# A change to a kernel

A Trainium2 kernel in raw Bass for eight cores. Each change is traced through the code before it is run; then its result is given, and at the end why.

## The inputs

From the reference program:

~~~python
D_MODEL = 1024
BATCH = 8
SEQ = 2048
DEPTH = 1
DEC_BATCH = 128
DEC_SEQ = 4
PAST_LEN = 16384
PAGE_SIZE = 128
N_META = 16
MIX_WIDTH = D_MODEL
POOL_WIDTH = MIX_WIDTH // 2
POOL_WINDOWS = (2, 4, 8, 16)
POOL_GROUPS = len(POOL_WINDOWS)
POOL_GC = POOL_WIDTH // POOL_GROUPS
POOL_CTX = max(POOL_WINDOWS) - 1
MLSTM_WIDTH = MIX_WIDTH - POOL_WIDTH
N_HEADS = 4
HEAD_DIM = MLSTM_WIDTH // N_HEADS
CHUNK = 64
D_FF = 4 * D_MODEL
EPS = 1e-6
IN_COLS = POOL_WIDTH + 4 * MLSTM_WIDTH + 2 * N_HEADS
kernel_name = "hymba_pool_mlstm_decoder_step"
def setup_inputs(seed: int = 0) -> dict:
    key = jax.random.key(seed)
    ks = jax.random.split(key, 20)
    f32 = jnp.float32
    nrm = lambda k, s, sc: jax.random.normal(k, s, f32) * sc
    b_forget = jnp.linspace(3.0, 6.0, N_HEADS)[None, :] + nrm(ks[9], (DEPTH, N_HEADS), 0.1)
    b_input = nrm(ks[10], (DEPTH, N_HEADS), 0.1)
    return {
        'x_prompt': nrm(ks[0], (BATCH, SEQ, D_MODEL), 1.0),
        'x_sample': nrm(ks[1], (DEC_BATCH, DEC_SEQ, D_MODEL), 1.0),
        'state_pool': nrm(ks[2], (DEPTH, DEC_BATCH, POOL_CTX, POOL_WIDTH), 1.0),
        'state_C': nrm(ks[3], (DEPTH, DEC_BATCH, N_HEADS, HEAD_DIM, HEAD_DIM), 0.3),
        'state_n': nrm(ks[4], (DEPTH, DEC_BATCH, N_HEADS, HEAD_DIM), 0.3),
        'state_m': nrm(ks[5], (DEPTH, DEC_BATCH, N_HEADS), 0.5),
        'meta_tokens': nrm(ks[6], (N_META, D_MODEL), 1.0),
        'norm1': 1.0 + nrm(ks[7], (DEPTH, D_MODEL), 0.05),
        'w_in': nrm(ks[8], (DEPTH, D_MODEL, IN_COLS), D_MODEL ** -0.5),
        'b_gate': jnp.concatenate([b_input, b_forget], axis=-1),
        'w_pool': nrm(ks[11], (DEPTH, POOL_GROUPS, POOL_GC, POOL_GC), POOL_GC ** -0.5),
        'pool_scale': 1.0 + nrm(ks[12], (DEPTH, POOL_WIDTH), 0.1),
        'head_gain': 1.0 + nrm(ks[13], (DEPTH, N_HEADS, HEAD_DIM), 0.05),
        'w_out': nrm(ks[14], (DEPTH, MIX_WIDTH, D_MODEL), MIX_WIDTH ** -0.5),
        'norm2': 1.0 + nrm(ks[15], (DEPTH, D_MODEL), 0.05),
        'w_up': nrm(ks[16], (DEPTH, D_MODEL, D_FF), D_MODEL ** -0.5),
        'w_down': nrm(ks[17], (DEPTH, D_FF, D_MODEL), D_FF ** -0.5),
        'norm_f': 1.0 + nrm(ks[18], (D_MODEL,), 0.05),
    }
~~~

## The kernel

This version passes the check below. Parts that the changes do not touch are left out, as marked.

~~~python
import numpy as np
import concourse.bass as bass
import concourse.mybir as mybir
from contextlib import ExitStack
from concourse.bass_utils import run_bass_kernel_spmd
F32 = mybir.dt.float32
BF16 = mybir.dt.bfloat16
ALU = mybir.AluOpType
AF = mybir.ActivationFunctionType
NCORES = 8
D = 1024
SEQ = 2048
NT = 16
# ... lines 14 to 18 left out
SAMP = 'S'
A_SEQ = [('g', SAMP), ('k', SAMP), ('g', 0), ('k', 0), ('g', 1), ('k', 1), ('v', SAMP), ('v', 0), ('v', 1),
         ('q', SAMP), ('q', 0), ('q', 1), ('u', SAMP), ('u', 0), ('u', 1), ('o', SAMP), ('o', 0), ('o', 1)]
M_SEQ = [('cl', SAMP), ('rb', SAMP), ('ds', SAMP), ('cl', 0), ('rb', 0), ('c01', SAMP), ('c23', SAMP), ('qk', SAMP), ('n1', SAMP),
         ('den', SAMP)]
EARLY = 4
T0_SEQ = [('xn', SAMP), ('xn', 0), ('xn', 1), ('xn', 2)]
# ... lines 26 to 45 stand in the diff
N1 = {k: n for n, k in enumerate(T1_SEQ)}
G_SAMP = ['TT', 'LF', 'FF', 'F0', 'F1', 'F2', 'F3', 'AA', 'MM', 'M0', 'M1', 'M2', 'M3', 'A3', 'MR3', 'MRm', 'L3', 'Lm',
          'WSA', 'MNEG', 'ms']
G_TILE = ['TT', 'LF', 'FF', 'AA', 'MM', 'AAr', 'MR', 'WSA', 'MNEG']
# ... lines 50 to 53 left out
SD = {w: n + 1 for n, w in enumerate(['wsm0', 'wsm1', 'wsm2', 'wsm3', 'kwm', 'kws', 'qss', 'n1a', 'pr0', 'pr1', 'pr2', 'pr3',
                                      'dn', 'zs0', 'zs1', 'zs2', 'zs3', 'd1', 'd2', 'd3', 'r2', 's1', 's3',
                                      'mh0', 'mh1', 'mh2', 'mh3'])}
PSET = {w: n + 1 for n, w in enumerate(['id0', 'ident_bf', 'wg0', 'wga', 'wgb', 'idf0', 'ident_f', 'zeros4', 'mc0', 'mc1', 'mc2',
                                        'maskb', 'ones_bf', 'ones_f', 'vtS', 'vt0', 'vt'])}
DOWN = [14, 15] + list(range(8)) + [SAMP] + list(range(8, 14))
def ev(t):
    return 1 if t == SAMP else t + 2
PLACES = ('g', 'u', 'k', 'mh', 'out', 'tr', 'x2')
FILL = {}
# ... lines 64 to 75 stand in the diff
    for _p in PLACES:
        M_FIRST[(_t, _p)] = _m
        _m += FILL[_t][_p]
M_SEAM = _m
# ... lines 80 to 89 left out
    if i < 56:
        return 2 * i + 2
    return UP_SAMP + i - 55
def x_loads(n):
# ... lines 94 to 100 stand in the diff
    def din(name, shape):
        return nc.dram_tensor(name, list(shape), F32, kind="ExternalInput").ap()
    def dout(name, shape):
        return nc.dram_tensor(name, list(shape), F32, kind="ExternalOutput").ap()
# ... lines 105 to 119 left out
    with ExitStack() as es:
        base = [((nc.sbuf_base + 63) // 64) * 64]
        top = 229344
        off = {}
        def sb(name, shape, dt=F32, at=None):
            n = 1
            for s in shape[1:]:
                n *= s
            size = n * (4 if dt == F32 else 2)
            o = base[0] if at is None else at
            t = nc.alloc_sbuf_tensor_at(name, list(shape), dt, offset=o, align_bytes=2 if dt == BF16 else 4)
            if at is None:
                base[0] = o + ((size + 31) // 32) * 32
            assert o + size <= top, (name, o + size)
            off[name] = o
            return t
# ... lines 136 to 139 left out
        def S(name):
            if name not in sems:
                sems[name] = es.enter_context(nc.semaphore("s_" + name))
            return sems[name]
# ... lines 144 to 149 left out
        ident_bf = sb("ident_bf", [128, 128], BF16); ident_f = sb("ident_f", [128, 128])
# ... lines 151 to 156 left out
        stat = sb("stat", [128, 12]); st1, st2, stf = stat[:, 0:2], stat[:, 2:4], [stat[:, 4 + 4 * i:8 + 4 * i] for i in range(2)]
        xn2T = [sb("xn2T%d" % i, [128, 8, 256], BF16) for i in range(2)]
        rr = [sb("rr%d" % i, [128, 512]) for i in range(2)]
        ast = [sb("ast%d" % i, [128, 2, 4, 128], BF16) for i in range(2)]
# ... lines 161 to 167 stand in the diff
        qT = [sb("qT%d" % i, [128, 4, 128], BF16) for i in range(2)]
        kT = [sb("kT%d" % i, [128, 4, 128], BF16) for i in range(2)]
        vt = [sb("vt%d" % i, [128, 4, 130], BF16) for i in range(2)]
        og = [sb("og%d" % i, [128, 512]) for i in range(2)]
# ... lines 172 to 177 left out
        xn = sb("xn", [128, D], BF16)
        mixT = sb("mixT", [128, 8, 128], BF16)
        FM = [sb("FM%d" % i, [4, 2, 128]) for i in range(2)]
# ... lines 181 to 184 left out
        numS = sb("numS", [128, 4, 129]); Cf = sb("Cf", [128, 4, 129]); Cb = [sb("Cb%d" % i, [128, 4, 130], BF16) for i in range(2)]
# ... lines 186 to 206 left out
        def a_bank(w, t):
            return PA[NA[(w, t)] % 2]
        def m_bank(w, t):
            return PM[NM[(w, t)] % 2]
        def h4(ap):
            return ap.rearrange("p (h t) -> p h t", h=4)
        def x_of(t):
            return xnTs if t == SAMP else xnT[t % 2]
        def rows_in(t):
            return rowsS if t == SAMP or (t < EARLY and t % 2) else rowsP
# ... lines 217 to 223 stand in the diff
            def free_a(w, t):
                n = NA[(w, t)]
                if n >= 2:
                    te.wait_ge(S('a%d_drained' % (n % 2)), n // 2)
            def filled_a(ins, w, t):
                ins.then_inc(S('a%d_filled' % (NA[(w, t)] % 2)), 1)
            def free_m(w, t):
                n = NM[(w, t)]
                if n >= 2:
                    te.wait_ge(S('m%d_drained' % (n % 2)), n // 2)
            def filled_m(ins, w, t):
                ins.then_inc(S('m%d_filled' % (NM[(w, t)] % 2)), 1)
            def xn_tr(w, t, n):
                c = N0[(w, t)]
                te.wait_ge(S('t0_drained'), c)
                te.wait_ge(S('xn_ready'), c + 1)
                for k in range(8):
                    ins = te.transpose(out=T0[:, k * 128:k * 128 + n], in_=xn[0:n, k * 128:(k + 1) * 128], identity=ident_bf[0:n, 0:n])
                ins.then_inc(S('t0_filled'), 1)
            def gates(t):
                n, X = width(t), x_of(t)
                free_a('g', t)
                te.wait_ge(S('t0_drained'), N0[('xn', t)] + 1)
                for k in range(8):
                    ins = te.matmul(a_bank('g', t)[:, 0:n], lhsT=wg[:, k, :], rhs=X[:, k, 0:n], start=k == 0, stop=k == 7)
                filled_a(ins, 'g', t)
            def fm(w, t):
                n, X, b = width(t), x_of(t), a_bank(w, t)
                if w == 'q' and t == SAMP:
                    n = 64
                free_a(w, t)
                te.wait_ge(S('w_in_' + w), 16)
                for c in range(4):
                    for k in range(8):
                        ins = te.matmul(b[:, c * 128:c * 128 + n], lhsT=INPROJ[w][:, k, c * 128:(c + 1) * 128], rhs=X[:, k, 0:n],
                                        start=k == 0, stop=k == 7)
                filled_a(ins, w, t)
# ... lines 261 to 269 left out
            def up(m):
# ... lines 271 to 273 left out
                if m < UP_SAMP or m >= UP_P7:
                    g, c = pair_block(m)
                    te.wait_ge(S('w_up%d' % (c // 2)), 16)
                    te.wait_ge(S('t0_drained'), N0[('x2', 2 * g + 1)] + 1)
# ... lines 278 to 282 left out
                else:
                    te.wait_ge(S('t0_drained'), N0[('x2', SAMP)] + 1)
# ... lines 285 to 290 left out
            def fill(t, place):
                for m in range(M_FIRST[(t, place)], M_FIRST[(t, place)] + FILL[t][place]):
                    up(m)
            def scores(t):
# ... lines 295 to 302 left out
                te.wait_ge(S('t1_drained'), N1[('kT', t)])
                for h in range(4):
                    ins = te.transpose(out=T1[:, h * 128:(h + 1) * 128], in_=kT[t % 2][:, h, :], identity=ident_bf[:])
                ins.then_inc(S('t1_filled'), 1)
            def numerators(t):
                n = NM[('qk', t)]
                te.wait_ge(S('m%d_drained' % (n % 2)), n // 2 + 1)
                n = NA[('v', t)]
                te.wait_ge(S('a%d_drained' % (n % 2)), n // 2 + 1)
                te.wait_ge(S('qs_ready'), t + 1)
                te.wait_ge(S('cb_ready'), t + 1)
                for w, h0 in (('n01', 0), ('n23', 2)):
                    free_m(w, t)
                    for h in (h0, h0 + 1):
                        o_ = m_bank(w, t)[:, (h - h0) * 129:(h - h0 + 1) * 129]
                        te.matmul(o_, lhsT=Pt[:, h, :], rhs=vt[t % 2][:, h, 0:129], start=True, stop=False)
                        ins = te.matmul(o_, lhsT=qs[t % 2][:, h, :], rhs=Cb[t % 2][:, h, 0:129], start=False, stop=True)
                    filled_m(ins, w, t)
            def state(t):
                if t == SAMP:
                    te.wait_ge(S('samp'), SD['kwm'])
# ... lines 324 to 348 left out
            def pool_mm(t):
                n = 64 if t == SAMP else 128
                Z = Zs if t == SAMP else zt[t % 2]
                free_a('pool', t)
                if t == SAMP:
                    te.wait_ge(S('samp'), SD['zs3'])
                else:
                    te.wait_ge(S('zt_ready'), t + 1)
                te.wait_ge(S('w_pool'), 16)
                for g in range(4):
                    ins = te.matmul(a_bank('pool', t)[:, g * 128:g * 128 + n], lhsT=w_pool_sb[:, g, :], rhs=Z[:, g, 0:n])
                filled_a(ins, 'pool', t)
            def mixh_tr(t):
                n = 64 if t == SAMP else 128
                te.wait_ge(S('t1_drained'), N1[('mh', t)])
                if t == SAMP:
                    te.wait_ge(S('samp'), SD['mh3'])
                else:
                    te.wait_ge(S('mixh_ready'), t + 1)
                for h in range(4):
                    ins = te.transpose(out=T1[:, h * 128:h * 128 + n], in_=mixh[0:n, h * 128:(h + 1) * 128], identity=ident_bf[0:n, 0:n])
                ins.then_inc(S('t1_filled'), 1)
            def out_proj(t):
                n = 64 if t == SAMP else 128
                te.wait_ge(S('t1_drained'), N1[('mh', t)] + 1)
# ... lines 374 to 392 left out
            te.wait_ge(S('pset'), PSET['ident_bf'])
            xn_tr('xn', SAMP, 80)
            xn_tr('xn', 0, 128)
            te.wait_ge(S('pset'), PSET['wgb'])
# ... lines 397 to 403 left out
            te.wait_ge(S('a%d_drained' % (NA[('k', SAMP)] % 2)), NA[('k', SAMP)] // 2 + 1)
            for h in range(4):
                ins = te.transpose(out=T1[0:80, h * 128:(h + 1) * 128], in_=kTs[:, h, :], identity=ident_bf[:])
            ins.then_inc(S('t1_filled'), 1)
# ... lines 408 to 433 left out
            te.wait_ge(S('samp'), SD['kws'])
            te.wait_ge(S('pset'), PSET['maskb'])
            for h in range(4):
                ins = te.matmul(m_bank('n1', SAMP)[:, h * 16:h * 16 + 16], lhsT=kws[:, h, :], rhs=maskb[:, :])
            filled_m(ins, 'n1', SAMP)
            free_m('den', SAMP)
            te.wait_ge(S('samp'), SD['pr3'])
            n = NM[('qk', SAMP)]
            te.wait_ge(S('m%d_drained' % (n % 2)), n // 2 + 1)
            for h in range(4):
                te.matmul(m_bank('den', SAMP)[0:64, h:h + 1], lhsT=prodn[:, h, :], rhs=ones_f[:, :])
            for h in range(4):
                ins = te.matmul(m_bank('den', SAMP)[0:64, 4 + h:5 + h], lhsT=PtS[:, h, :], rhs=ones_bf[:, :])
            filled_m(ins, 'den', SAMP)
            tm('o', SAMP)
# ... lines 449 to 476 stand in the diff
                pool_mm(t)
                mixh_tr(t)
                if n < NT:
                    tm('o', n)
# ... lines 481 to 509 stand in the diff
                for jj in range(2):
                    j = 2 * e + jj
                    te.wait_ge(S('kz_ready'), j + 1)
                    if j >= 2:
                        te.wait_ge(S('cs_drained'), j - 1)
                    for h in range(4):
                        ins = te.matmul(PS[j % 2][:, h * 128:(h + 1) * 128], lhsT=kz[j % 2][:, h, :], rhs=vtS[0:64, h, 0:128])
                    ins.then_inc(S('cs_filled'), 1)
            for n in range(17):
# ... lines 519 to 521 left out
                for half in range(2):
# ... lines 523 to 535 left out
                    ins.then_inc(S('d_filled'), 1)
# ... lines 537 to 542 left out
        def act_program():
            def A(out, in_, func, **kw):
                return se.activation(out=out, in_=in_, func=func, **kw)
# ... lines 546 to 552 left out
            def a_filled(w, t):
                n = NA[(w, t)]
                se.wait_ge(S('a%d_filled' % (n % 2)), n // 2 + 1)
            def a_drained(ins, w, t):
                ins.then_inc(S('a%d_drained' % (NA[(w, t)] % 2)), 1)
            def m_filled(w, t):
                n = NM[(w, t)]
                se.wait_ge(S('m%d_filled' % (n % 2)), n // 2 + 1)
            def m_drained(ins, w, t):
                ins.then_inc(S('m%d_drained' % (NM[(w, t)] % 2)), 1)
            def norm(x_, st_, n, c):
# ... lines 564 to 568 left out
                after_own(A(xn[0:n, :], x_, AF.Copy, scale=st_[0:n, 1:2])).then_inc(S('xn_ready'), 1)
# ... lines 570 to 572 left out
            def norm2(t):
                i, n = (16, 64) if t == SAMP else (t, 128)
                c = NA[('out1', t)]
                se.wait_ge(S('a%d_drained' % (c % 2)), c // 2 + 1)
                norm(xt[i % 4][0:n, :], st2, n, N0[('x2', t)])
            def softplus(t):
# ... lines 579 to 582 left out
                after_own(A(g_[32:36, 1, 0:n], g_[32:36, 1, 0:n], AF.Ln, bias=1.0)).then_inc(S('softplus'), 1)
            def gate_exps(t):
# ... lines 585 to 588 left out
                A(rows[:, WS_, 0:n], rows[:, WS_, 0:n], AF.Exp).then_inc(S('gate_exps'), 1)
            def relu(m):
# ... lines 591 to 593 left out
                A(rr[m % 2][:], PU[m % 2][:], AF.Relu).then_inc(S('rr_full'), 1)
            def fill(t, place):
                for m in range(M_FIRST[(t, place)], M_FIRST[(t, place)] + FILL[t][place]):
                    relu(m)
            def u_evict(t):
# ... lines 599 to 601 left out
                a_drained(A(utile[t % 2][:, :, 15:143], h4(a_bank('u', t)[:]), AF.Copy), 'u', t)
            def q_evict(t):
                a_filled('q', t)
                if t >= 2:
                    n = NM[('c01', t - 2)]
                    se.wait_ge(S('m%d_filled' % (n % 2)), n // 2 + 1)
                    se.wait_ge(S('qs_ready'), t - 1)
                a_drained(A(qT[t % 2][:], h4(a_bank('q', t)[:]), AF.Copy, scale=QSC), 'q', t)
            def v_evict(t):
                a_filled('v', t)
                se.wait_ge(S('pset'), PSET['vt'])
                if t >= 2:
                    n = NM[('c23', t - 2)]
                    se.wait_ge(S('m%d_filled' % (n % 2)), n // 2 + 1)
                a_drained(A(vt[t % 2][:, :, 0:128], h4(a_bank('v', t)[:]), AF.Copy), 'v', t)
            def o_exp(t):
# ... lines 618 to 620 left out
                if t != SAMP and t >= 2:
                    se.wait_ge(S('mixh_ready'), t - 1)
                a_drained(A(o_[0:n, :], a_bank('o', t)[0:n, :], AF.Exp, scale=-1.0), 'o', t)
            def o_gate(t):
# ... lines 625 to 629 left out
                after_own(A(o_[0:n, :], o_[0:n, :], AF.Exp, scale=-1.0)).then_inc(S('og_raw'), 1)
            def decays(t):
# ... lines 632 to 636 left out
                else:
                    se.wait_ge(S('rb'), 16 * (t - EARLY + 1))
                    se.wait_ge(S('cl%d' % (t % 3)), 16 * ((t - EARLY) // 3 + 1))
# ... lines 640 to 645 left out
                if t < EARLY:
                    if t >= 1:
                        se.wait_ge(S('qs_ready'), t)
                    own(A(RB[:], h4(m_bank('rb', t)[:]), AF.Exp, scale=-1.0))
                    seen = own.n
                    for h in range(4):
                        ins = A(Dt[:, h, :], m_bank('rb', t)[:, h * 128:(h + 1) * 128], AF.Exp, scale=-1.0, bias=c[:, h:h + 1])
                    m_drained(ins, 'rb', t)
                    A(dec[t % 2][:], RB[:, :, 127], AF.Copy)._wait_ge(S('act'), seen).then_inc(S('inter'), 1)
                else:
                    for h in range(4):
                        ins = A(Dt[:, h, :], RB[:, h, :], AF.Exp, scale=-1.0, bias=c[:, h:h + 1])
                    ins.then_inc(S('dt_exp'), 1)
                    own(A(RB[:], RB[:], AF.Exp, scale=-1.0)._wait_ge(S('dt_exp'), t - EARLY + 1))
                    after_own(A(dec[t % 2][:], RB[:, :, 127], AF.Copy)).then_inc(S('inter'), 1)
# ... lines 661 to 676 stand in the diff
                    se.wait_ge(S('samp'), SD['s1'])
                else:
                    se.wait_ge(S('tail'), 6 * t + 5)
                own(A(W[0:n, 8:12], W[0:n, 4:8], AF.Ln, scale=1.0 / 128, bias=EPS))
                after_own(A(W[0:n, 8:12], W[0:n, 8:12], AF.Exp, scale=-0.5)).then_inc(S('hrstd'), 1)
            def cb(t):
                n = NM[('c23', t - 1 if t else SAMP)]
                se.wait_ge(S('m%d_drained' % (n % 2)), n // 2 + 1)
                A(Cb[t % 2][:, :, 0:129], Cf[:], AF.Copy).then_inc(S('cb_ready'), 1)
            def mixt(t):
                n = 64 if t == SAMP else 128
                i = 16 if t == SAMP else t
                se.wait_ge(S('t1_filled'), N1[('mh', t)] + 1)
                if i >= 1:
                    c = NA[('out1', before(t))]
                    se.wait_ge(S('a%d_filled' % (c % 2)), c // 2 + 1)
                A(mixT[:, 4:8, 0:n], h4(T1[:, 0:512])[:, :, 0:n], AF.Copy).then_inc(S('t1_drained'), 1)
# ... lines 694 to 704 left out
            a_drained(A(vtS[:, :, 0:128], h4(a_bank('v', SAMP)[0:80, :]), AF.Copy), 'v', SAMP)
            v_evict(0)
            se.wait_ge(S('gate'), NG[('MR3', SAMP)])
            A(decr[:, :], rowsS[:, MR_, 0:64].rearrange("h (j t) -> h j t", t=4)[:, :, 3], AF.Exp, scale=-1.0).then_inc(S('decr'), 1)
# ... lines 709 to 711 left out
            a_drained(A(qTs[:], h4(a_bank('q', SAMP)[:])[:, :, 0:64], AF.Copy, scale=QSC), 'q', SAMP)
# ... lines 713 to 717 left out
            A(RBs[:], bS[:, :, 0:64], AF.Exp, scale=-1.0).then_inc(S('inters'), 1)
            for h in range(4):
                ins = A(Dts[:, h, :], bS[0:64, h, 0:64], AF.Exp, scale=-1.0, bias=colS[0:64, h:h + 1])
            m_drained(ins, 'rb', SAMP)
# ... lines 722 to 724 left out
            se.wait_ge(S('samp'), SD['kws'])
            A(ktm[:], h4(T1[0:80, 0:512]), AF.Copy).then_inc(S('t1_drained'), 1)
# ... lines 727 to 732 left out
            for g in range(4):
                ins = A(Us4[:, g, :, 15:19], uS[:, g, 0:64].rearrange("p (j t) -> p j t", t=4), AF.Copy)
            ins.then_inc(S('us_ready'), 1)
            a_drained(A(utile[0][:, :, 0:15], uS[:, :, 65:80], AF.Copy), 'u', SAMP)
# ... lines 737 to 742 left out
            norm1(2)
            o_gate(1)
            o_gate(SAMP)
# ... lines 746 to 762 stand in the diff
                    q_evict(n)
                if t < NT - 1:
                    cb(t + 1)
                if n < NT:
# ... lines 767 to 794 stand in the diff
                i = n + 2
                rows_ = 64 if DOWN[n] == SAMP else 128
                s_ = stf[n % 2]
# ... lines 798 to 800 left out
                own(A(junk[0:rows_, :], xt[i % 4][0:rows_, :], AF.Square, accum_out=s_[0:rows_, 0:1]))
                own(after_own(A(s_[0:rows_, 1:2], s_[0:rows_, 0:1], AF.Ln, scale=1.0 / D, bias=EPS)))
                after_own(A(s_[0:rows_, 1:2], s_[0:rows_, 1:2], AF.Exp, scale=-0.5)).then_inc(S('frstd'), 1)
        def dve_program():
# ... lines 805 to 809 left out
            def samp(ins, w):
                ins.then_inc(S('samp'), 1)
                samp.n += 1
                assert samp.n == SD[w], w
# ... lines 814 to 818 left out
            def tt(out, a, b, op):
                return ve.tensor_tensor(out=out, in0=a, in1=b, op=op)
            def ts(out, a, s1, op):
                return ve.tensor_scalar(out=out, in0=a, scalar1=s1, scalar2=None, op0=op)
            def stt(out, a, s, b, op0, op1):
                return ve.scalar_tensor_tensor(out=out, in0=a, scalar=s, in1=b, op0=op0, op1=op1)
# ... lines 825 to 830 left out
            def after_samp(ins):
                ins._wait_ge(S('samp'), samp.n)
                return ins
            def a_filled(w, t):
                n = NA[(w, t)]
                ve.wait_ge(S('a%d_filled' % (n % 2)), n // 2 + 1)
            def a_drained(ins, w, t):
                ins.then_inc(S('a%d_drained' % (NA[(w, t)] % 2)), 1)
            def m_filled(w, t):
                n = NM[(w, t)]
                ve.wait_ge(S('m%d_filled' % (n % 2)), n // 2 + 1)
            def m_drained(ins, w, t):
                ins.then_inc(S('m%d_drained' % (NM[(w, t)] % 2)), 1)
# ... lines 844 to 846 left out
            def xnt(t):
                n, X = width(t), x_of(t)
                ve.wait_ge(S('t0_filled'), N0[('xn', t)] + 1)
                if t == SAMP:
                    ve.wait_ge(S('small_in'), 16)
                elif t >= 2:
                    c = NA[('o', t - 2)]
                    ve.wait_ge(S('a%d_filled' % (c % 2)), c // 2 + 1)
                tt(X[:, :, 0:n], T0.rearrange("p (k t) -> p k t", k=8)[:, :, 0:n], gcol1.unsqueeze(2).to_broadcast([128, 8, n]),
                   ALU.mult).then_inc(S('t0_drained'), 1)
            def xn2t(t):
                n = 64 if t == SAMP else 128
                ve.wait_ge(S('t0_filled'), N0[('x2', t)] + 1)
                if t == SAMP:
                    o_ = xn2Ts[:, :, :]
                else:
                    o_ = xn2T[(t // 2) % 2][:, :, (t % 2) * 128:(t % 2 + 1) * 128]
                    if t >= 4:
                        ve.wait_ge(S('u_filled'), 16 * (t // 2 - 1))
                tt(o_, T0.rearrange("p (k t) -> p k t", k=8)[:, :, 0:n], gcol2.unsqueeze(2).to_broadcast([128, 8, n]),
                   ALU.mult).then_inc(S('t0_drained'), 1)
            def gate_in(t):
# ... lines 869 to 871 left out
                a_drained(ts(g_[:, 0, 0:n], a_bank('g', t)[0:36, 0:n], bcol[:, 0:1], ALU.add), 'g', t)
# ... lines 873 to 875 left out
            def gate_samp():
                n = 80
                rows, fm = rowsS, FM[1]
                ve.wait_ge(S('softplus'), 1)
                gate(stt(rows[:, LF_, 0:n], gxS[32:36, 0, 0:n], 0.0, gxS[32:36, 1, 0:n], ALU.min, ALU.subtract), 'LF', SAMP)
                ve.wait_ge(S('pset'), PSET['zeros4'])
# ... lines 882 to 905 left out
            def gate_rows(t):
                rows, g_, fm, pf = rows_in(t), gx[t % 2], FM[t % 2], FM[1 - t % 2]
# ... lines 908 to 979 left out
            def fill(t, place):
                for m in range(M_FIRST[(t, place)], M_FIRST[(t, place)] + FILL[t][place]):
                    square(m)
            def cf(t):
# ... lines 984 to 989 left out
                for w, h0 in (('c01', 0), ('c23', 2)):
# ... lines 991 to 994 left out
                    m_drained(ins, w, t)
            def den(t):
                W, d = colW[t % 2], numS[:, :, 128]
# ... lines 998 to 1002 left out
            def head_scale(t):
                W = colW[t % 2]
                ve.wait_ge(S('ssq'), ssq_of(t))
                tail(after_tail(tt(W[:, 4:8], W[:, 4:8], W[:, 12:16], ALU.mult)))
            def mix_heads(t):
                W = colW[t % 2]
                ve.wait_ge(S('hrstd'), ssq_of(t))
                tail(tt(W[:, 8:12], W[:, 8:12], W[:, 0:4], ALU.mult))
                ve.wait_ge(S('og_ready'), t + 1 if t < 2 else t + 2)
                if t >= 1:
                    ve.wait_ge(S('t1_filled'), N1[('mh', before(t))] + 1)
                ve.wait_ge(S('tail'), tail.n)
                for h in range(4):
                    hc = slice(h * 128, (h + 1) * 128)
                    ins = stt(mixh[:, hc], numS[:, h, 0:128], W[:, 8 + h:9 + h], og[t % 2][:, hc], ALU.mult, ALU.mult)
                ins.then_inc(S('mixh_ready'), 1)
            def pool_z(t):
# ... lines 1020 to 1026 left out
                stt(Z[:, 3, :], Wb[:, 2, 15:143], 0.0625, U[:, 3, 15:143], ALU.mult, ALU.subtract).then_inc(S('zt_ready'), 1)
            def pool_mix(t):
                n = 64 if t == SAMP else 128
                a_filled('pool', t)
                i = 16 if t == SAMP else t
                if i >= 1:
                    a_filled('out1', before(t))
                a_drained(tt(mixT[:, 0:4, 0:n], h4(a_bank('pool', t)[:])[:, :, 0:n], pscol.unsqueeze(2).to_broadcast([128, 4, n]), ALU.mult),
                          'pool', t)
            def out_add(t, half):
                i, n = (16, 64) if t == SAMP else (t, 128)
                w = 'out%d' % half
                x_ = xt[i % 4][0:n, half * 512:(half + 1) * 512]
                a_filled(w, t)
                if t == SAMP:
                    ve.wait_ge(S('x0'), 16 * 5)
                a_drained(tt(x_, x_, a_bank(w, t)[0:n, :], ALU.add), w, t)
# ... lines 1044 to 1055 left out
            m_drained(ve.tensor_copy(out=colS[:], in_=m_bank('cl', SAMP)[0:80, 0:12]), 'cl', SAMP)
            m_drained_wait('cl', SAMP)
            ve.wait_ge(S('pset'), PSET['mc2'])
            for h in range(4):
                samp(ts(wsm[:, :, h], maskcols[:, :], colS[:, 8 + h:9 + h], ALU.mult), 'wsm%d' % h)
            ve.wait_ge(S('t1_filled'), N1[('kT', SAMP)] + 1)
# ... lines 1062 to 1065 left out
            m_drained(ve.tensor_copy(out=decS[:], in_=m_bank('ds', SAMP)[:, 0:64].rearrange("p (h j) -> p h j", h=4)), 'ds', SAMP)
            columns(0)
            gate_rows(1)
            for w, h0 in (('c01', 0), ('c23', 2)):
                m_filled(w, SAMP)
                m_drained(ve.tensor_copy(out=Cf[:, h0:h0 + 2, :], in_=m_bank(w, SAMP)[:, 0:258].rearrange("p (h t) -> p h t", h=2)), w, SAMP)
            m_filled('qk', SAMP)
            ve.wait_ge(S('dts_ready'), 2)
            m_drained(tt(PtS[:], h4(m_bank('qk', SAMP)[:])[0:64, :, 0:64], Dts[:], ALU.mult), 'qk', SAMP)
# ... lines 1075 to 1081 left out
            ve.wait_ge(S('samp'), SD['qss'])
            for i in range(4):
                samp(tt(prodn[:].rearrange("p h (j t) -> p h j t", t=4)[:, :, :, i], qss[:].rearrange("p h (j t) -> p h j t", t=4)[:, :, :, i],
                        n0v, ALU.mult), 'pr%d' % i)
            m_filled('n1', SAMP)
            m_drained(after_samp(tt(n1s[:], n1s[:], m_bank('n1', SAMP)[:, 0:64].rearrange("p (h j) -> p h j", h=4), ALU.add)), 'n1', SAMP)
            m_filled('den', SAMP)
            m_drained(ve.tensor_copy(out=den8[:], in_=m_bank('den', SAMP)[0:64, 0:8]), 'den', SAMP)
            m_drained_wait('den', SAMP)
            samp(tt(colSw[:, 16:20], den8[:, 0:4], den8[:, 4:8], ALU.add), 'dn')
            pool_z(0)
            ve.wait_ge(S('us_sums'), 1)
            U4, Ua4, Ub4 = [b[:].rearrange("p (g j) i -> p g j i", j=16) for b in (Us, Usa, Usb)]
            for g, src in enumerate((Ua4[:, 0], Ub4[:, 0], Ua4[:, 2], Ub4[:, 2])):
# ... lines 1096 to 1129 stand in the diff
                fill(t, 'mh')
# ... lines 1131 to 1164 stand in the diff
                C_ = C0f[e % 3]
                ve.wait_ge(S('c0f%d' % (e % 3)), 16 * (e // 3 + 1))
                for jj in range(2):
                    j = 2 * e + jj
                    ve.wait_ge(S('cs_filled'), j + 1)
                    for h in range(4):
                        ins = stt(C_[:, jj * 4 + h, :], C_[:, jj * 4 + h, :], decS[:, h, j:j + 1], PS[j % 2][:, h * 128:(h + 1) * 128],
                                  ALU.mult, ALU.add)
                    ins.then_inc(S('cs_drained'), 1)
            for n in range(17):
# ... lines 1175 to 1179 left out
                for half in range(2):
                    d = 2 * n + half
                    xh = x_[:, half * 512:(half + 1) * 512]
                    ve.wait_ge(S('d_filled'), d + 1)
                    tt(xh, xh, PS[2 + d % 4][0:rows_, :], ALU.add).then_inc(S('d_drained'), 1)
# ... lines 1185 to 1187 left out
                stt(x_, x_, stf[n % 2][0:rows_, 1:2], gfB[0:rows_, :], ALU.mult, ALU.mult).then_inc(S('y_ready'), 1)
                if 2 <= n < 10:
                    sample_state(n - 2)
        def pool_program():
            def pset(ins, w):
                ins.then_inc(S('pset'), 1)
# ... lines 1194 to 1196 left out
            def after_pset(ins):
                ins._wait_ge(S('pset'), pset.n)
# ... lines 1199 to 1201 left out
            def tt(out, a, b, op):
                return ge.tensor_tensor(out=out, in0=a, in1=b, op=op)
# ... lines 1204 to 1207 left out
            def window_sums(t):
# ... lines 1209 to 1217 left out
                tt(Wa[:, :, 1:143], U[:, :, 1:143], U[:, :, 0:142], ALU.add).then_inc(S('sums'), 1)
                tt(Wb[:, :, 3:143], Wa[:, 1:4, 3:143], Wa[:, 1:4, 1:141], ALU.add)._wait_ge(S('sums'), 3 * t + 1).then_inc(S('sums'), 1)
                tt(Wa[:, 2:4, 7:143], Wb[:, 1:3, 7:143], Wb[:, 1:3, 3:139], ALU.add)._wait_ge(S('sums'), 3 * t + 2).then_inc(S('sums'), 1)
                tt(Wb[:, 2, 15:143], Wa[:, 3, 15:143], Wa[:, 3, 7:135], ALU.add)._wait_ge(S('sums'), 3 * t + 3).then_inc(S('win_sums'), 1)
# ... lines 1222 to 1227 left out
            def mask(t):
# ... lines 1229 to 1231 left out
                else:
                    ge.wait_ge(S('dt_exp'), t - EARLY + 1)
                keep(Dt[:], [[0, 4], [1, 128]], ALU.is_ge, 0, -1).then_inc(S('dt_ready'), 1)
            def queries(t):
# ... lines 1236 to 1238 left out
                if t >= 2:
                    n = NM[('n23', t - 2)]
                    ge.wait_ge(S('m%d_filled' % (n % 2)), n // 2 + 1)
                tt(qs[t % 2][:], qT[t % 2][:], RB[:], ALU.mult).then_inc(S('qs_ready'), 1)
            def head_gains(t, count):
# ... lines 1244 to 1246 left out
                tt(o_[0:n, :], o_[0:n, :], hgB[0:n, :], ALU.mult).then_inc(S('og_ready'), 1)
# ... lines 1248 to 1562 left out
~~~

## The check

Each version is built for the chip and then run in the instruction-level simulator with its race detector on. The run must end, and the outputs must be finite and agree with the reference within bounds. A version can fail by a data race, a semaphore race, a deadlock, NaN or inf, wrong values, a read of memory that it has not written, or a refusal by the build. The simulator fills memory that was never written with NaN and refuses most reads of bytes that still belong to an earlier tile.

## Change 1, to the kernel above

~~~diff
--- before.py
+++ after.py
@@ -26,20 +26,22 @@
 T1_SEQ = [('kT', SAMP)]
 C0_SLOTS = range(3, 11)
 S_SLOT = 13
+LATE_TR = (1, 2)
 for _t in range(NT):
     _n = _t + 2
-    A_SEQ += [(_w, _n) for _w in 'guqkv' if _n < NT]
+    _in = _n < NT
+    _s = _t == S_SLOT
+    A_SEQ += ([('g', _n), ('u', _n)] if _in else []) + ([('pool', SAMP)] if _s else []) + ([('q', _n)] if _in else [])
+    A_SEQ += ([('out0', SAMP), ('out1', SAMP)] if _s else []) + ([('k', _n), ('v', _n)] if _in else [])
     A_SEQ += [('c0', _t - 3)] if _t in C0_SLOTS else []
-    A_SEQ += [('pool', _t)] + ([('o', _n)] if _n < NT else []) + [('out0', _t), ('out1', _t)]
+    A_SEQ += [('pool', _t)] + ([('o', _n)] if _in else []) + [('out0', _t), ('out1', _t)]
     M_SEQ += [(_w, _t) for _w in ('qk', 'n01', 'n23')] + ([('cl', _t + 1), ('rb', _t + 1)] if _t + 1 < EARLY else [])
-    M_SEQ += [(_w, _t) for _w in ('c01', 'c23')]
-    T0_SEQ += ([('xn', _t + 3)] if _t + 3 < NT else []) + [('x2', _t)]
-    T1_SEQ += [('kT', _t), ('mh', _t)]
-    if _t == S_SLOT:
-        M_SEQ += [('nv', SAMP), ('nt', SAMP)]
-        T1_SEQ += [('mh', SAMP)]
-        A_SEQ += [('pool', SAMP), ('out0', SAMP), ('out1', SAMP)]
-        T0_SEQ += [('x2', SAMP)]
+    M_SEQ += [(_w, _t) for _w in ('c01', 'c23')] + ([('nv', SAMP), ('nt', SAMP)] if _t == S_SLOT - 1 else [])
+    T0_SEQ += [('xn', _n), ('x2', _t - 1)] if _t in LATE_TR else []
+    T0_SEQ += [('xn', _t + 3)] if _t + 1 not in LATE_TR and _t + 3 < NT else []
+    T0_SEQ += [('x2', SAMP)] if _s else []
+    T0_SEQ += [('x2', _t)] if _t + 1 not in LATE_TR else []
+    T1_SEQ += [('kT', _t)] + ([('mh', SAMP)] if _s else []) + [('mh', _t)]
 NA = {k: n for n, k in enumerate(A_SEQ)}
 NM = {k: n for n, k in enumerate(M_SEQ)}
 N0 = {k: n for n, k in enumerate(T0_SEQ)}
@@ -64,12 +66,16 @@
 for _t in range(NT):
     if _t < 2:
         FILL[_t] = dict.fromkeys(PLACES, 0)
+    elif _t == 2:
+        FILL[_t] = {'g': 0, 'u': 2, 'k': 1, 'mh': 0, 'out': 1, 'tr': 3, 'x2': 1}
     elif _t < NT - 4:
         FILL[_t] = {'g': 1, 'u': 1, 'k': 1, 'mh': 0, 'out': 1, 'tr': 3, 'x2': 1}
     elif _t < NT - 2:
         FILL[_t] = {'g': 1, 'u': 1, 'k': 1, 'mh': 0, 'out': 1, 'tr': 1, 'x2': 1}
+    elif _t < NT - 1:
+        FILL[_t] = {'g': 3, 'u': 3, 'k': 2, 'mh': 1, 'out': 0, 'tr': 2, 'x2': 1}
     else:
-        FILL[_t] = {'g': 3, 'u': 3, 'k': 2, 'mh': 1, 'out': 0, 'tr': 2, 'x2': 1}
+        FILL[_t] = {'g': 2, 'u': 2, 'k': 2, 'mh': 1, 'out': 0, 'tr': 3, 'x2': 2}
 M_FIRST = {}
 _m = 0
 for _t in range(NT):
@@ -94,7 +100,7 @@
     b = (n + 2) % 4
     return (6 if b == 0 else 5) + (n - (2, 3, 4, 5)[b]) // 4
 def ssq_of(t):
-    return 15 if t == SAMP else t + 1 + (t > S_SLOT)
+    return S_SLOT + 1 if t == SAMP else t + 1 + (t >= S_SLOT)
 def build_nc():
     nc = bass.Bass("TRN2", target_bir_lowering=False, dynamic_dma_scratch_size=4096)
     te, se, ve, ge, sy = nc.tensor, nc.scalar, nc.vector, nc.gpsimd, nc.sync
@@ -161,7 +167,7 @@
         vtS = sb("vtS", [80, 4, 130], BF16); ktm = sb("ktm", [80, 4, 128], BF16); wsm = sb("wsm", [80, 17, 4])
         decS = sb("decS", [128, 4, 16]); qss = sb("qss", [128, 4, 64], BF16); PtS = sb("PtS", [64, 4, 64], BF16)
         numC = sb("numC", [128, 4, 64]); Zs = sb("Zs", [128, 4, 64], BF16); ogs = sb("ogs", [64, 512])
-        colS = sb("colS", [80, 12]); colSw = sb("colSw", [64, 20]); C0b = sb("C0b", [128, 8, 128], BF16)
+        colS = sb("colS", [80, 12]); colSw = sb("colSw", [64, 20]); C0b = sb("C0b", [128, 8, 128], BF16); numX = sb("numX", [64, 4, 128], at=off["C0b"])
         xn2Ts = sb("xn2Ts", [128, 8, 64], BF16)
         mix_base = base[0]
         xnT = [sb("xnT%d" % i, [128, 8, 128], BF16) for i in range(2)]
@@ -217,7 +223,7 @@
         def gx_of(t):
             return gxS if t == SAMP else gx[t % 2]
         def before(t):
-            return S_SLOT if t == SAMP else SAMP if t == S_SLOT + 1 else t - 1
+            return S_SLOT - 1 if t == SAMP else SAMP if t == S_SLOT else t - 1
         def width(t):
             return 80 if t == SAMP else 128
         def pe_program():
@@ -449,28 +455,59 @@
             tm('o', 0)
             tm('o', 1)
             xn_tr('xn', 2, 128)
+            def sample_num():
+                free_m('nv', SAMP)
+                c = NM[('qk', SAMP)]
+                te.wait_ge(S('m%d_drained' % (c % 2)), c // 2 + 1)
+                for h in range(4):
+                    ins = te.matmul(m_bank('nv', SAMP)[:, h * 64:(h + 1) * 64], lhsT=vtS[0:64, h, 0:128], rhs=PtS[:, h, :])
+                filled_m(ins, 'nv', SAMP)
+            def sample_turn():
+                free_m('nt', SAMP)
+                c = NM[('nv', SAMP)]
+                te.wait_ge(S('m%d_drained' % (c % 2)), c // 2 + 1)
+                for h in range(4):
+                    ins = te.transpose(out=m_bank('nt', SAMP)[0:64, h * 128:(h + 1) * 128], in_=numC[:, h, :], identity=ident_f[:])
+                filled_m(ins, 'nt', SAMP)
             for t in range(NT):
                 n = t + 2
                 scores(t)
-                if n < NT:
+                if t in LATE_TR:
+                    xn_tr('xn', n, 128)
+                    numerators(t)
                     gates(n)
-                fill(t, 'g')
-                numerators(t)
+                else:
+                    if n < NT:
+                        gates(n)
+                    fill(t, 'g')
+                    numerators(t)
                 if n < NT:
                     fm('u', n)
-                fill(t, 'u')
+                if t == S_SLOT:
+                    mixh_tr(SAMP)
+                    pool_mm(SAMP)
+                if t in LATE_TR:
+                    xn_tr('x2', t - 1, 128)
+                else:
+                    fill(t, 'u')
                 if t + 1 < EARLY:
                     row_columns(t + 1)
                     row_spread(t + 1)
                     fm('q', n)
                 state(t)
-                if t == S_SLOT + 1:
-                    xn_tr('x2', SAMP, 64)
+                if t in LATE_TR:
+                    fill(t, 'u')
+                if t == S_SLOT - 1:
+                    sample_num()
+                if n < NT and t + 1 >= EARLY:
+                    fm('q', n)
+                if t == S_SLOT:
+                    out_proj(SAMP)
                 if n < NT:
-                    if t + 1 >= EARLY:
-                        fm('q', n)
                     fm('k', n)
                     tm('v', n)
+                if t == S_SLOT - 1:
+                    sample_turn()
                 if t in C0_SLOTS:
                     sample_c0(t - 3)
                 fill(t, 'k')
@@ -481,29 +518,14 @@
                 fill(t, 'mh')
                 out_proj(t)
                 fill(t, 'out')
-                if t + 3 < NT:
+                if t + 1 not in LATE_TR and t + 3 < NT:
                     xn_tr('xn', t + 3, 128)
                 if t == S_SLOT:
-                    free_m('nv', SAMP)
-                    n = NM[('qk', SAMP)]
-                    te.wait_ge(S('m%d_drained' % (n % 2)), n // 2 + 1)
-                    for h in range(4):
-                        ins = te.matmul(m_bank('nv', SAMP)[:, h * 64:(h + 1) * 64], lhsT=vtS[0:64, h, 0:128], rhs=PtS[:, h, :])
-                    filled_m(ins, 'nv', SAMP)
-                    free_m('nt', SAMP)
-                    te.wait_ge(S('pset'), PSET['ident_f'])
-                    n = NM[('nv', SAMP)]
-                    te.wait_ge(S('m%d_drained' % (n % 2)), n // 2 + 1)
-                    for h in range(4):
-                        ins = te.transpose(out=m_bank('nt', SAMP)[0:64, h * 128:(h + 1) * 128], in_=numC[:, h, :], identity=ident_f[:])
-                    filled_m(ins, 'nt', SAMP)
+                    xn_tr('x2', SAMP, 64)
                 fill(t, 'tr')
-                xn_tr('x2', t, 128)
+                if t + 1 not in LATE_TR:
+                    xn_tr('x2', t, 128)
                 fill(t, 'x2')
-                if t == S_SLOT:
-                    mixh_tr(SAMP)
-                    pool_mm(SAMP)
-                    out_proj(SAMP)
             for m in range(M_SEAM, U_ALL):
                 up(m)
             def sample_state(e):
@@ -661,16 +683,14 @@
             def num_evict(t):
                 if t >= 1:
                     se.wait_ge(S('mixh_ready'), t)
-                if t == S_SLOT + 1:
-                    se.wait_ge(S('samp'), SD['mh3'])
                 for w, h0 in (('n01', 0), ('n23', 2)):
                     m_filled(w, t)
                     m_drained(A(numS[:, h0:h0 + 2, :], m_bank(w, t)[:, 0:258].rearrange("p (h t) -> p h t", h=2), AF.Copy), w, t)
-            def squares(t, n, W):
+            def squares(t, n, W, num):
                 c = NM[('nt', SAMP) if t == SAMP else ('n23', t)]
                 se.wait_ge(S('m%d_drained' % (c % 2)), c // 2 + 1)
                 for h in range(4):
-                    ins = A(hj[0:n, h, :], numS[0:n, h, 0:128], AF.Square, accum_out=W[0:n, 4 + h:5 + h])
+                    ins = A(hj[0:n, h, :], num[0:n, h, 0:128], AF.Square, accum_out=W[0:n, 4 + h:5 + h])
                 ins.then_inc(S('ssq'), 1)
             def head_rstd(t, n, W):
                 if t == SAMP:
@@ -746,17 +766,22 @@
             for t in range(NT):
                 n = t + 2
                 fill(t, 'g')
+                if t in LATE_TR:
+                    norm2(t - 1)
                 if n < NT:
                     softplus(n)
-                if t == S_SLOT + 1:
-                    norm2(SAMP)
                 num_evict(t)
-                squares(t, 128, colW[t % 2])
+                squares(t, 128, colW[t % 2], numS)
+                if n >= NT:
+                    head_rstd(t, 128, colW[t % 2])
                 if n < NT:
                     u_evict(n)
+                if t == S_SLOT:
+                    mixt(SAMP)
+                fill(t, 'u')
+                if n < NT:
                     gate_exps(n)
-                head_rstd(t, 128, colW[t % 2])
-                fill(t, 'u')
+                    head_rstd(t, 128, colW[t % 2])
                 if t + 1 < EARLY:
                     decays(t + 1)
                 if n < NT:
@@ -767,28 +792,30 @@
                     v_evict(n)
                 if EARLY <= t + 1 < NT:
                     decays(t + 1)
+                if t == S_SLOT - 1:
+                    m_filled('nt', SAMP)
+                    c = NA[('c0', 7)]
+                    se.wait_ge(S('a%d_filled' % (c % 2)), c // 2 + 1)
+                    m_drained(A(numX[:], h4(m_bank('nt', SAMP)[0:64, :]), AF.Copy), 'nt', SAMP)
+                    squares(SAMP, 64, colSw, numX)
                 fill(t, 'k')
                 mixt(t)
                 if n < NT:
                     o_exp(n)
+                if t == S_SLOT:
+                    norm2(SAMP)
                 fill(t, 'mh')
                 if t + 3 < NT:
                     norm1(t + 3)
                 if n < NT:
                     o_gate(n)
                 fill(t, 'out')
-                if t == S_SLOT:
-                    m_filled('nt', SAMP)
-                    se.wait_ge(S('mixh_ready'), S_SLOT + 1)
-                    m_drained(A(numS[0:64, :, 0:128], h4(m_bank('nt', SAMP)[0:64, :]), AF.Copy), 'nt', SAMP)
-                    squares(SAMP, 64, colSw)
-                norm2(t)
+                if t + 1 not in LATE_TR:
+                    norm2(t)
                 fill(t, 'tr')
-                if t == S_SLOT:
+                if t == S_SLOT - 1:
                     head_rstd(SAMP, 64, colSw)
                 fill(t, 'x2')
-                if t == S_SLOT:
-                    mixt(SAMP)
             for m in range(M_SEAM, U_ALL):
                 relu(m)
             for n in range(17):
@@ -1096,34 +1123,54 @@
                 samp(stt(Zs[:, g, :].rearrange("p (j t) -> p j t", t=4), src[:, :, 15:19], 1.0 / WIN[g], U4[:, g, :, 15:19],
                          ALU.mult, ALU.subtract), 'zs%d' % g)
             xnt(2)
+            W = colSw
             for t in range(NT):
                 n = t + 2
-                if t == S_SLOT + 1:
-                    out_add(SAMP, 0)
-                    out_add(SAMP, 1)
                 pt(t)
                 kw_(t)
+                if t in LATE_TR:
+                    xnt(n)
                 if n < NT:
                     gate_in(n)
                 fill(t, 'g')
                 den(t)
+                if t in LATE_TR:
+                    xn2t(t - 1)
                 if n < NT:
                     gate_rows(n)
                 head_scale(t)
-                fill(t, 'u')
+                if t == S_SLOT:
+                    pool_mix(SAMP)
+                if n >= NT:
+                    mix_heads(t)
+                if t not in LATE_TR:
+                    fill(t, 'u')
                 if t + 1 < EARLY:
                     columns(t + 1)
                 cf(t)
-                if t == S_SLOT + 1:
-                    xn2t(SAMP)
-                mix_heads(t)
+                if t in LATE_TR:
+                    fill(t, 'u')
+                if n < NT:
+                    mix_heads(t)
+                if t == S_SLOT - 1:
+                    m_filled('nv', SAMP)
+                    c = NA[('c0', 7)]
+                    ve.wait_ge(S('a%d_drained' % (c % 2)), c // 2 + 1)
+                    m_drained(tt(numC[:], numC[:], m_bank('nv', SAMP)[:, 0:256].rearrange("p (h t) -> p h t", h=4), ALU.add), 'nv', SAMP)
+                    samp(stt(W[:, 0:4], W[:, 16:20], -1.0, W[:, 16:20], ALU.mult, ALU.max), 'd1')
+                    samp(after_samp(tt(W[:, 0:4], W[:, 0:4], colS[0:64, 4:8], ALU.max)), 'd2')
+                    samp(after_samp(ve.reciprocal(out=W[:, 0:4], in_=W[:, 0:4])), 'd3')
+                    samp(after_samp(tt(W[:, 12:16], W[:, 0:4], W[:, 0:4], ALU.mult)), 'r2')
+                if t == S_SLOT:
+                    out_add(SAMP, 0)
+                    out_add(SAMP, 1)
                 if n < NT:
                     k_evict(n)
-                fill(t, 'k')
                 if t in C0_SLOTS:
                     e = t - 3
                     a_filled('c0', e)
                     a_drained(ve.tensor_copy(out=numC[:, :, 8 * e:8 * e + 8], in_=a_bank('c0', e)[:, 0:32].rearrange("p (h t) -> p h t", h=4)), 'c0', e)
+                fill(t, 'k')
                 pool_mix(t)
                 if t + 1 < NT:
                     pool_z(t + 1)
@@ -1131,34 +1178,26 @@
                 out_add(t, 0)
                 out_add(t, 1)
                 fill(t, 'out')
-                if t + 3 < NT:
+                if t + 1 not in LATE_TR and t + 3 < NT:
                     xnt(t + 3)
                 if t == S_SLOT:
-                    m_filled('nv', SAMP)
-                    c = NA[('c0', 7)]
-                    ve.wait_ge(S('a%d_drained' % (c % 2)), c // 2 + 1)
-                    m_drained(tt(numC[:], numC[:], m_bank('nv', SAMP)[:, 0:256].rearrange("p (h t) -> p h t", h=4), ALU.add), 'nv', SAMP)
-                    W = colSw
-                    samp(stt(W[:, 0:4], W[:, 16:20], -1.0, W[:, 16:20], ALU.mult, ALU.max), 'd1')
-                    samp(after_samp(tt(W[:, 0:4], W[:, 0:4], colS[0:64, 4:8], ALU.max)), 'd2')
-                    samp(after_samp(ve.reciprocal(out=W[:, 0:4], in_=W[:, 0:4])), 'd3')
-                    samp(after_samp(tt(W[:, 12:16], W[:, 0:4], W[:, 0:4], ALU.mult)), 'r2')
+                    xn2t(SAMP)
                 fill(t, 'tr')
-                if t == S_SLOT:
+                if t == S_SLOT - 1:
                     ve.wait_ge(S('ssq'), ssq_of(SAMP))
                     samp(after_samp(tt(W[:, 4:8], W[:, 4:8], W[:, 12:16], ALU.mult)), 's1')
-                xn2t(t)
+                if t + 1 not in LATE_TR:
+                    xn2t(t)
                 fill(t, 'x2')
-                if t == S_SLOT:
+                if t == S_SLOT - 1:
                     ve.wait_ge(S('hrstd'), ssq_of(SAMP))
                     samp(tt(W[:, 8:12], W[:, 8:12], W[:, 0:4], ALU.mult), 's3')
                     ve.wait_ge(S('og_ready'), 3)
-                    ve.wait_ge(S('t1_filled'), N1[('mh', S_SLOT)] + 1)
+                    ve.wait_ge(S('t1_filled'), N1[('mh', S_SLOT - 1)] + 1)
                     ve.wait_ge(S('samp'), SD['s3'])
                     for h in range(4):
                         hc = slice(h * 128, (h + 1) * 128)
-                        samp(stt(mixh[0:64, hc], numS[0:64, h, 0:128], W[:, 8 + h:9 + h], ogs[:, hc], ALU.mult, ALU.mult), 'mh%d' % h)
-                    pool_mix(SAMP)
+                        samp(stt(mixh[0:64, hc], numX[:, h, :], W[:, 8 + h:9 + h], ogs[:, hc], ALU.mult, ALU.mult), 'mh%d' % h)
             for m in range(M_SEAM, U_ALL):
                 square(m)
             def sample_state(e):
~~~

### Trace

1. Hunks in order.
 - Sequence tables: `LATE_TR = (1, 2)`; A_SEQ, M_SEQ, T0_SEQ, T1_SEQ reordered. The sample's pool/out work moves into t=13, `nv`/`nt` to t=12.
 - FILL: t=2 becomes g 0, u 2; t=15 is redistributed.
 - `ssq_of`: the sample takes count 14.
 - New `numX` [64,4,128] fp32 at the offset of `C0b`.
 - `before`: sample between tiles 12 and 13.
 - PE loop: late transposes at t=1,2, `fill(t,'u')` after `state` there; sample_num, sample_turn, sample pool/out moved; an `ident_f` wait removed.
 - ACT `num_evict` loses its mh3 wait; `squares` takes its source.
 - ACT loop: norm2 of t-1, gate_exps and head_rstd, sample pieces moved.
 - DVE loop: the same pieces moved, `fill(t,'u')` after `cf` for late t.

2. Does PE follow A_SEQ at t=13? The table gives g15, u15, pool S, q15, out0 S, out1 S, k15, v15, pool13, o15, out0, out1. PE issues gates, `fm('u')`, `pool_mm(SAMP)`, `fm('q')`, `out_proj(SAMP)`, k, v, then pool 13. They agree.

3. T0 at t=0..2. The table gives xn3, x2 0, xn4, x2 1, xn5, x2 2. ACT: norm1(3) at t=0; norm2(0), norm1(4) at t=1; norm2(1), norm1(5), norm2(2) at t=2. DVE: xnt(3), xn2t(0), xnt(4), xn2t(1), xnt(5), xn2t(2). All three match, so the `xn_ready` and `t0_drained` counts agree. T1 at t=13 is kT13, mh S, mh 13, and PE matches.

4. FILL totals: t=2 is 0+2+1+0+1+3+1 = 8, as before; t=15 is 2+2+2+1+0+3+2 = 12, as before. M_SEAM stays 116. `up(0)` now first runs in the 'u' place of t=2 and waits for `N0[('x2', 1)] + 1`; PE has issued `xn_tr('x2', 1, 128)` earlier in that trip, and DVE runs `xn2t(1)` after `den(2)`. That wait can be met.

5. `ssq_of`: tile 12 is 13, the sample 14, tile 13 is 15. ACT runs squares(12), squares(SAMP) at t=12, squares(13) at t=13, with the head_rstd calls in the same order. Consistent.

6. numX is 4·128·4 = 2048 bytes per partition; C0b is 8·128·2 = 2048. ACT writes numX after `se.wait_ge(S('a%d_filled' % (c % 2)), c // 2 + 1)` for `('c0', 7)`, so the last printed matmul group of C0b has finished. DVE reads numX after `ve.wait_ge(S('ssq'), ssq_of(SAMP))`, incremented after the squares, which themselves waited for the copy's `nt` drain. Closed. num_evict no longer shares numS with the sample, so its lost wait is harmless.

7. The removed `PSET['ident_f']` wait needs count 7; PE has already waited for `PSET['maskb']`, count 12, before the loop. The later wait covers it.

8. M_SEQ numbering, needed for the moved fill. Ten entries precede the loop. t=0 takes 10..16, t=1 takes 17..23. t=2: qk 24, n01 25, n23 26, cl3 27, rb3 28, c01 29, c23 30. rb3 and c23(2) are both on bank 0. Under `free_m`, index 30 waits for `m0_drained` ≥ 15. The even indices 0..28 number fifteen, and rb3 is the fifteenth, so c23(2) cannot be issued until rb3 is drained.

9. Who drains rb3? `row_spread(3)` fills it in trip t=2 (t+1 = 3 < EARLY = 4). Its drain is `m_drained(ins, 'rb', t)` in ACT's `decays(3)`, the `t < EARLY` branch. No other printed line drains it.

10. Where does ACT reach decays(3)? ACT's trip t=2 runs: fill 'g' (0), norm2(1), softplus(4), num_evict(2), squares, u_evict(4), then `fill(t, 'u')`, then gate_exps(4) and head_rstd(2), and only then `if t + 1 < EARLY: decays(t + 1)`. `FILL[2]['u']` is 2, so ACT must pass `relu(0)` and `relu(1)` first. `relu(m)` does `A(rr[m % 2][:], PU[m % 2][:], AF.Relu)`, which needs PE's up(0). Its wait stands in left-out lines 591-593, but a read of PU without one would be a race.

11. Where does PE reach up(0)? In trip t=2, a member of LATE_TR: scores, `xn_tr('xn', 4)`, numerators, gates(4), u(4), `xn_tr('x2', 1)`, row_columns(3), row_spread(3), q(4), `state(t)`, and only then `if t in LATE_TR: fill(t, 'u')`. So state(2) comes before up(0). Before the change the fill stood ahead of row_columns on PE and ahead of decays on ACT, which agreed; the change moves it on PE and DVE but leaves ACT's fill ahead of decays.

12. Can PE pass state(2)? Its c01 (29) needs cl3 (27), drained by DVE's columns(3), which now precedes DVE's fill. Its c23 needs rb3, drained by decays(3). The cycle is: ACT relu(0) waits for PE up(0); up(0) stands behind state(2); state(2)'s c23 waits for decays(3); decays(3) stands behind relu(0). The body of `state` is left out in lines 324-348, but c23 shares the bank with rb3, DVE's `cf` drains both c01 and c23, and `free_m` is the kernel's guard for that bank. The Trainium skill's PSUM page says colliding engines on one bank are not arbitrated, so such a guard is required.

13. Could something else break the cycle? DVE: `cf(2)` waits for c23, then `fill(t,'u')`; it drains nothing for rb3. Engine order cannot help: the Trainium skill's TensorE page has matmuls in program order, with only weight loads pulled ahead, and ScalarE is strict FIFO. At t=1 FILL is zero in every place, so the trip passes and ACT reaches decays(2). At t=0 nothing is late. The stall is first met at t=2.

14. Remaining places, briefly. At t=12, sample_num needs c01(12) drained by cf, and sample_turn needs nv drained by DVE ahead of k_evict; v14 needs only q14 drained by ACT. No cycle there. At t=13, `out1 S` needs q15 drained by ACT before v_evict, and v15 needs out_add of the sample on DVE; no cycle. The sync program that loads the sample rows is left out.

15. Weighing. The tables, the numX alias and the sample's new slot close on the printed lines. The ACT/PE order of the 'u' fill against decays(3)/state(2) at t=2 closes a wait cycle on every schedule. The forecast is a deadlock; the remaining doubt is the unseen body of `state`.

Verdict before the run: it deadlocks (chance of passing: 5 in 100).

### Result

The version deadlocked.

~~~text
DeadlockException: Deadlock detected!
simulate(): machine quiescent with 5 timeline(s) still parked — deadlock:
  Core 0: ACT waits for PE, PE waits for ACT.
  Core 0: ACT is stuck at I-9174 (EventSemaphore, just before kernel.py:567): s_u_filled (Sem142) is 0 and must be >= 1. PE I-2173 (Matmult, kernel.py:287) would add 1, but comes 20 instructions after I-2153, where PE is stuck; 131 more instructions would add to it.
  Core 0: PE is stuck at I-2153 (EventSemaphore, just before kernel.py:339): s_m0_drained (Sem111) is 14 and must be >= 15. ACT I-9193 (Activation, kernel.py:567) would add 1, but comes 19 instructions after I-9174, where ACT is stuck; 34 more instructions would add to it.
  Core 0: SP is stuck at I-194 (EventSemaphore, just before kernel.py:1384): s_gate_exps (Sem121) is 5 and must be >= 6. ACT I-9180 (Activation, kernel.py:567) would add 1, but comes 6 instructions after I-9174, where ACT is stuck; 11 more instructions would add to it.
  Core 0: DVE is stuck at I-10744 (EventSemaphore, just before kernel.py:851): s_m0_filled (Sem182) is 15 and must be >= 16. PE I-2155 (Matmult, kernel.py:339) would add 1, but comes 2 instructions after I-2153, where PE is stuck; 33 more instructions would add to it.
  Core 0: PL is stuck at I-793 (EventSemaphore, just before kernel.py:1240): s_m0_drained (Sem111) is 14 and must be >= 15. ACT I-9193 (Activation, kernel.py:567) would add 1, but comes 19 instructions after I-9174, where ACT is stuck; 34 more instructions would add to it.
~~~

## Trying a fix

Steps 8 to 12 of the trace found this cycle. ACT's `s_u_filled` 0 of 1 is `relu(0)` awaiting `up(0)`; PE's `s_m0_drained` 14 of 15 is c23(2) awaiting rb3's drain in `decays(3)`. ACT's 'u' fill needs the place that PE and DVE already give it.

~~~diff
--- before.py
+++ after.py
@@ -779,5 +779,6 @@
                 if t == S_SLOT:
                     mixt(SAMP)
-                fill(t, 'u')
+                if t not in LATE_TR:
+                    fill(t, 'u')
                 if n < NT:
                     gate_exps(n)
@@ -785,4 +786,6 @@
                 if t + 1 < EARLY:
                     decays(t + 1)
+                if t in LATE_TR:
+                    fill(t, 'u')
                 if n < NT:
                     q_evict(n)
~~~

At t=2 ACT now drains rb3 in `decays(3)` before `relu(0)`, so PE can issue c23(2), finish `state(2)` and reach `up(0)`. Neither needs `q_evict(4)`, which follows the fill. At t=1 the fill is empty, and all other trips keep their order. No count or buffer changes. The doubt is a fault hidden behind this stall, chiefly the left-out loads of the sample's rows, which are now consumed at t=13. Chance of passing: 82 in 100.

The patched version passed the check.

The run confirms that the stall at t=2 is gone and that no second fault hid behind it in the simulator; the patched version was not run on a chip. The patch cures the fault: it reorders work on ACT alone and drops no wait or count. It keeps the whole change and gives up only ACT's `relu(0)` and `relu(1)` ahead of `gate_exps(4)`, `head_rstd(2)` and `decays(3)`. The doubt about the sample's rows did not come true.

## Why change 1 failed

Deciding rule, from the code: one engine's order must not place a wait before the signal that the awaited engine itself needs before it can satisfy that wait. Before the change the 'u' fill stood ahead of `row_columns` on PE and ahead of `decays` on ACT, so the two orders agreed. The skill's in-order ScalarE queue and in-order matmuls leave no escape, so a chip would hang too (not run).

The trace in hindsight. Steps 8 to 12 decided it, and they hold. Step 10 had `relu`'s wait left out, and step 12 the body of `state`; the message settles both, with ACT parked on `u_filled` and PE on `m0_drained`. Step 13's blocked `cf` agrees with DVE parked on `m0_filled` 15 of 16. No second fault was named, none showed, and the patched version keeps the tables, numX and the sample's new slot.

To carry over. When a block of work is moved past other work on some engines of a producer-consumer chain, check its place on every engine in that chain, and for each bank between the old and new place find who drains it and what that engine waits for first.
